# A change to a kernel

A Trainium2 kernel in Tile. Each change is traced through the code before it is run; then its result is given, and at the end why.

## The inputs

From the reference program:

~~~python
D_MODEL = 1024
BATCH = 1
SEQ = 2048
DEPTH = 2
N_MIXERS = 2
EPS = 1e-6
SSM_EXPAND = 2
SSM_D_INNER = SSM_EXPAND * D_MODEL
SSM_HEAD_DIM = 64
SSM_HEADS = SSM_D_INNER // SSM_HEAD_DIM
SSM_GROUPS = 8
SSM_HEADS_PER_GROUP = SSM_HEADS // SSM_GROUPS
SSM_STATE = 128
SSM_CONV = 4
SSM_CHUNK = 128
SSM_BC_DIM = SSM_GROUPS * SSM_STATE
SSM_CONV_DIM = SSM_D_INNER + 2 * SSM_BC_DIM
SSM_IN_DIM = SSM_D_INNER + SSM_CONV_DIM + SSM_HEADS
ATT_HEAD_DIM = 64
ATT_Q_HEADS = D_MODEL // ATT_HEAD_DIM
ATT_KV_HEADS = 4
ATT_GQA = ATT_Q_HEADS // ATT_KV_HEADS
ATT_WIDTH = ATT_Q_HEADS * ATT_HEAD_DIM
ATT_KV_WIDTH = ATT_KV_HEADS * ATT_HEAD_DIM
ATT_IN_DIM = 2 * ATT_WIDTH + 2 * ATT_KV_WIDTH
WINDOW = 128
ATT_BLOCK = 128
ROPE_THETA = 500000.0
ROPE_DIM = ATT_HEAD_DIM // 4
N_SSM_LAYERS = (DEPTH + 1) // 2
N_ATT_LAYERS = DEPTH // 2
kernel_name = "hybrid_ssd_swa_sink_trunk"
_drawn_inputs = setup_inputs
def setup_inputs(seed: int = 0) -> dict:
    key = jax.random.key(seed)
    ks = jax.random.split(key, 16)
    f32 = jnp.float32
    nS, nA = N_SSM_LAYERS, N_ATT_LAYERS
    x = jax.random.normal(ks[0], (BATCH, SEQ, D_MODEL), f32)
    positions = jnp.broadcast_to(jnp.arange(SEQ, dtype=jnp.int32), (BATCH, SEQ))
    pre_norm = 1.0 + 0.1 * jax.random.normal(ks[1], (DEPTH, D_MODEL), f32)
    post_norm = 1.0 + 0.1 * jax.random.normal(ks[2], (DEPTH, D_MODEL), f32)
    ssm_w_in = jax.random.normal(ks[3], (nS, D_MODEL, SSM_IN_DIM), f32) * D_MODEL ** -0.5
    ssm_conv_w = jax.random.normal(ks[4], (nS, SSM_CONV, SSM_CONV_DIM), f32) * SSM_CONV ** -0.5
    ssm_conv_b = 0.02 * jax.random.normal(ks[5], (nS, SSM_CONV_DIM), f32)
    dt0 = jnp.exp(jax.random.uniform(ks[6], (nS, SSM_HEADS), f32)
                  * (np.log(0.1) - np.log(0.001)) + np.log(0.001)).astype(f32)
    ssm_dt_bias = dt0 + jnp.log(-jnp.expm1(-dt0))
    ssm_a_log = jnp.log(jax.random.uniform(ks[7], (nS, SSM_HEADS), f32, 1.0, 16.0))
    ssm_d = 1.0 + 0.1 * jax.random.normal(ks[8], (nS, SSM_HEADS), f32)
    ssm_gate_norm = 1.0 + 0.1 * jax.random.normal(ks[9], (nS, SSM_D_INNER), f32)
    ssm_w_out = jax.random.normal(ks[10], (nS, SSM_D_INNER, D_MODEL), f32) * SSM_D_INNER ** -0.5
    att_w_in = jax.random.normal(ks[11], (nA, D_MODEL, ATT_IN_DIM), f32) * D_MODEL ** -0.5
    att_sinks = 0.5 * jax.random.normal(ks[12], (nA, ATT_Q_HEADS), f32)
    att_w_out = jax.random.normal(ks[13], (nA, ATT_WIDTH, D_MODEL), f32) * ATT_WIDTH ** -0.5
    return {"x": x, "positions": positions, "pre_norm": pre_norm, "post_norm": post_norm,
            "ssm_w_in": ssm_w_in, "ssm_conv_w": ssm_conv_w, "ssm_conv_b": ssm_conv_b,
            "ssm_dt_bias": ssm_dt_bias, "ssm_a_log": ssm_a_log, "ssm_d": ssm_d,
            "ssm_gate_norm": ssm_gate_norm, "ssm_w_out": ssm_w_out,
            "att_w_in": att_w_in, "att_sinks": att_sinks, "att_w_out": att_w_out}
def setup_inputs(seed=0):
    import zlib
    import numpy as np
    out = dict(_drawn_inputs(seed))
    spreads = {}
    factors = {'att_sinks': 8.0}
    for name, (base, spread) in spreads.items():
        noise = np.random.default_rng([zlib.crc32(name.encode()), seed]).standard_normal(out[name].shape)
        drawn = base * np.exp(spread * noise) if base else spread * noise
        out[name] = __import__('jax').numpy.asarray(drawn.astype(out[name].dtype))
    for name, factor in factors.items():
        out[name] = (out[name] * factor).astype(out[name].dtype)
    return out
~~~

## The kernel

This version passes the check below. Parts that the changes do not touch are left out, as marked.

~~~python
import math
from contextlib import ExitStack
import numpy as np
import concourse.bass as bass
import concourse.tile as tile
from concourse import mybir
from concourse._compat import with_exitstack
from concourse.masks import make_identity
F32 = mybir.dt.float32
F32R = mybir.dt.float32r
I32 = mybir.dt.int32
U32 = mybir.dt.uint32
# ... lines 13 to 17 left out
P = 128
T = 2048
D = 1024
KD = D // P
DI = 2048
NG = 8
NH = 32
BLK = 512
EPS = 1e-6
# ... lines 27 to 33 left out
def drain(g):
    for _ in g:
        pass
def interleave(main, cost, side, n_side):
    done, at = 0, 0.0
    for w in main:
        at += w
        want = min(n_side, int(at * n_side / cost))
        while done < want:
            next(side, None)
            done += 1
    drain(side)
class Trunk:
    def __init__(self, tc, io, out):
        self.tc = tc
        self.nc = tc.nc
        self.io = io
        self.out = out
    def consts(self, pool):
        nc = self.nc
        self.ident = pool.tile([P, P], F32, name="ident")
        make_identity(nc, self.ident)
        self.identr = pool.tile([P, P], F32R, name="identr")
        nc.vector.tensor_copy(self.identr, self.ident)
        self.ones = pool.tile([P, P], F32, name="ones")
        nc.gpsimd.memset(self.ones, 1.0)
        self.triu = pool.tile([P, P], F32, name="triu")
        nc.gpsimd.affine_select(self.triu, self.ones, pattern=[[1, P]], compare_op=ALU.is_ge,
# ... lines 62 to 64 left out
    def rsqrt(self, out, ss, scale, eps, eng_scale=None):
        nc = self.nc
        nc.vector.tensor_scalar(out, ss, scale, eps, ALU.mult, ALU.add)
        nc.gpsimd.tensor_tensor(out, out, self.mhalf, ALU.pow)
    def mm3(self, ps, sh, sl, mh, ml, first, last):
        nc = self.nc
        nc.tensor.matmul(ps, sh, mh, start=first, stop=False)
        nc.tensor.matmul(ps, sh, ml, start=False, stop=False)
        nc.tensor.matmul(ps, sl, mh, start=False, stop=last)
    def prep(self, src, b, wn, hs, rss=None):
        nc = self.nc
# ... lines 76 to 98 stand in the diff
                nc.vector.tensor_tensor(lv, pt, hv.bitcast(F32), ALU.subtract)
            yield 3.0
    def split_w(self, src, cols):
        nc = self.nc
        kt = src.shape[0] // P
        raw = self.wp.tile([P, kt, cols], F32, tag="wr", name="wraw")
        nc.sync.dma_start(raw, src.rearrange("(k p) c -> p k c", p=P))
        hi = self.wp.tile([P, kt, cols], F32R, tag="wh", name="whi")
        nc.scalar.activation(hi, raw, AF.Copy)
        lo = self.wp.tile([P, kt, cols], F32R, tag="wl", name="wlo")
        nc.gpsimd.tensor_tensor(lo, raw, hi.bitcast(F32), ALU.subtract)
        return hi, lo
    def rope_tables(self, wp):
        nc = self.nc
        NT = T // P
        pi = wp.tile([NT, P], I32, name="posi")
        nc.sync.dma_start(pi, self.io["positions"][0].rearrange("(i p) -> i p", p=P))
        pf = wp.tile([NT, P], F32, name="posf")
        nc.vector.tensor_copy(pf, pi)
        pt = self.tp.tile([P, NT], F32, tag="tr", name="pt")
        nc.tensor.transpose(pt, pf, self.ident[0:NT, 0:NT])
        ang = wp.tile([P, NT, 8], F32, name="ang")
        for j in range(8):
            nc.vector.tensor_scalar(ang[:, :, j], pt, float(np.float32(500000.0 ** (-j / 8.0))), None, ALU.mult)
# ... lines 123 to 125 left out
        nc.vector.tensor_scalar(n, n, magic, None, ALU.add)
        nc.vector.tensor_scalar(n, n, magic, None, ALU.subtract)
        nh = wp.tile([P, NT, 8], F32, name="rnh")
        nc.vector.tensor_scalar(nh, n, 1.0 / 4096, None, ALU.mult)
        nc.vector.tensor_scalar(nh, nh, magic, None, ALU.add)
        nc.vector.tensor_scalar(nh, nh, magic, None, ALU.subtract)
        nc.vector.tensor_scalar(nh, nh, 4096.0, None, ALU.mult)
        nc.vector.tensor_tensor(n, n, nh, ALU.subtract)
        left, parts = 2 * math.pi, []
        for bits in (9, 21):
            c = math.floor(left * 2.0 ** bits) / 2.0 ** bits
            parts.append(c)
            left -= c
        parts.append(float(np.float32(left)))
        for c in parts:
            for m in (nh, n):
                nc.vector.scalar_tensor_tensor(ang, m, -c, ang, ALU.mult, ALU.add)
# ... lines 143 to 147 left out
        nc.vector.tensor_scalar(n, n, -1.0, math.pi / 2, ALU.mult, ALU.add)
        nc.scalar.activation(self.cs2[:, :, 0:8], n, AF.Sin)
        nc.vector.tensor_copy(self.cs2[:, :, 8:16], self.cs2[:, :, 0:8])
        nc.scalar.activation(self.junk[:, 0:8], n[:, 0, :], AF.Tanh)
    def out_load(self, pool, tag, w_out, k0, scale):
        nc = self.nc
        hi = pool.tile([P, 4, D], F32R, tag=tag, name="oh")
# ... lines 155 to 161 stand in the diff
            nc.vector.scalar_tensor_tensor(lo[:, j, :], raw, sc, hi[:, j, :].bitcast(F32), ALU.mult, ALU.subtract)
        return hi, lo
    def out_piece(self, st, ws, src, i, k0, nk, kt, gated):
        nc = self.nc
        ts = slice(i * P, (i + 1) * P)
        yr = self.wp.tile([P, nk, P], F32, tag="wr", name="yr")
        nc.sync.dma_start(yr, src[k0 * P:(k0 + nk) * P, ts].rearrange("(k p) t -> p k t", p=P))
        yh = self.wp.tile([P, nk, P], F32R, tag="wh", name="yh")
        nc.scalar.activation(yh, yr, AF.Copy)
        yl = self.wp.tile([P, nk, P], F32R, tag="wl", name="yl")
        nc.gpsimd.tensor_tensor(yl, yr, yh.bitcast(F32), ALU.subtract)
        if gated:
# ... lines 174 to 180 stand in the diff
        for k in range(nk):
            hi, lo = ws[(k0 + k) // 4]
            j = (k0 + k) % 4
            for m, (y, w) in enumerate(((yh, hi), (yh, lo), (yl, hi))):
                for h in range(2):
                    nc.tensor.matmul(st["u"][h], y[:, k, :], w[:, j, 512 * h:512 * h + 512],
                                     start=k0 + k == 0 and m == 0, stop=k0 + k == kt - 1 and m == 2)
            yield 1.3
    def out_finish(self, st, i, xin, xout, pw, gated, rs=None):
        nc = self.nc
# ... lines 191 to 197 stand in the diff
            nc.scalar.activation(self.junk[:, 512 * h:512 * h + 512], st["u"][h], AF.Square, accum_out=s2[:, h:h + 1])
        q = small("q")
        nc.vector.tensor_tensor(q, s2[:, 0:1], s2[:, 1:2], ALU.add)
# ... lines 201 to 209 stand in the diff
            nc.vector.tensor_tensor(q, q, r1, ALU.mult)
            self.rsqrt(s, q, 1.0 / D, EPS)
# ... lines 212 to 218 stand in the diff
            nc.vector.tensor_tensor(xt[:, hs], v[:, hs], xt[:, hs], ALU.add)
            nc.sync.dma_start(xout[ts, hs], xt[:, hs])
        if rs is not None:
            ss = small("ss")
            nc.scalar.activation(self.junk, xt, AF.Square, accum_out=ss)
            self.rsqrt(rs, ss, 1.0 / D, EPS)
    def att(self, ctx, x1, oT, wn, rs1, hs0, wout, sts):
        nc, io = self.nc, self.io
        w_in = io["att_w_in"][0]
        KO, VO, GO = QW, QW + KVW, QW + 2 * KVW
        if True:
            wp = self.pool(ctx, "c_w", 2)
            cp = self.pool(ctx, "c_c")
            ap = self.pool(ctx, "c_a", 2)
            cpp = self.pool(ctx, "c_p", 1, space=PSUM)
            nsink = cp.tile([P, 16], F32, name="nsink")
            nc.sync.dma_start(nsink, io["att_sinks"][0].partition_broadcast(P))
            nc.vector.tensor_scalar(nsink, nsink, -1.0, None, ALU.mult)
            tril = cp.tile([P, P], F32, name="tril")
            nc.gpsimd.affine_select(tril, self.ones, pattern=[[-1, P]], compare_op=ALU.is_ge,
                                    fill=0.0, base=0, channel_multiplier=1)
            mprev = cp.tile([P, P], F32, name="mprev")
            nc.vector.tensor_tensor(mprev, self.ones, self.triu, ALU.subtract)
            tmask = tril.bitcast(U32).unsqueeze(1).to_broadcast([P, 2, P])
            ksave = [cp.tile([P, 2, P], F32R, name=f"ksave{n}") for n in range(4)]
            vsave = [cp.tile([P, 64], F32, name=f"vsave{n}") for n in range(4)]
            NS = 64
            S = [dict() for _ in range(NS)]
            gates = {}
            hss = {}
            def load_qkv(kv):
                ws = []
                for k in range(KD):
                    raw = wp.tile([P, 384], F32, tag="qr", name="qr", bufs=4)
                    rows = slice(k * P, (k + 1) * P)
                    nc.sync.dma_start(raw[:, 0:256], w_in[rows, 256 * kv:256 * kv + 256])
                    nc.sync.dma_start(raw[:, 256:320], w_in[rows, KO + 64 * kv:KO + 64 * kv + 64])
                    nc.sync.dma_start(raw[:, 320:384], w_in[rows, VO + 64 * kv:VO + 64 * kv + 64])
                    hi = wp.tile([P, 384], F32R, tag="qh", name="qh", bufs=10)
                    nc.scalar.activation(hi, raw, AF.Copy)
# ... lines 259 to 274 left out
            def proj(n, ws, hs):
                hf, kv, i = n // 32, n // 8 % 4, n % 8
# ... lines 277 to 306 left out
            def stage_a(n):
                hf, kv, i = n // 32, n // 8 % 4, n % 8
                qs, ks = S[n]["qs"], S[n]["ks"]
                tq = self.tp.tile([P, 4, P], F32, tag="tr", name="tq")
# ... lines 311 to 331 left out
            def stage_b(n):
                hf, kv, i = n // 32, n // 8 % 4, n % 8
                first = hf == 0 and i == 0
# ... lines 335 to 358 left out
                for r in range(4):
                    nc.scalar.activation(s[:, r, :], s[:, r, :], AF.Exp, bias=nm[:, r:r + 1], scale=0.125,
                                         accum_out=ds[:, r:r + 1])
# ... lines 362 to 365 left out
            def stage_c(n):
                hf, kv, i = n // 32, n // 8 % 4, n % 8
                p = S[n]["p"]
                tt = self.tp.tile([P, 4, P], F32, tag="tr", name="tt")
# ... lines 370 to 374 left out
                if not (hf == 0 and i == 0):
# ... lines 376 to 378 left out
            def stage_d(n):
                hf, kv, i = n // 32, n // 8 % 4, n % 8
# ... lines 381 to 383 left out
                if pp is not None:
                    vp = S[n - 1]["vt"] if i else vsave[kv]
                pv = pc.rearrange("p (a e) i -> p e a i", e=2)
                for e in range(2):
                    nc.tensor.matmul(ot[64 * e:64 * e + 64], vt, pv[:, e], start=True, stop=pp is None)
                if pp is not None:
# ... lines 390 to 400 left out
                if i % 2 == 1:
                    t0 = (8 * hf + i - 1) * P
                    nc.sync.dma_start(
                        oT[256 * kv:256 * kv + 256, t0:t0 + 2 * P].rearrange("(a p) t -> p a t", p=P), og)
            def lagged(f, n):
                if 0 <= n < NS:
                    f(n)
            gate = iter(())
            head = iter(())
            hs = hs0
            for n in range(NS + 3):
# ... lines 412 to 420 stand in the diff
                        ws = load_qkv(kv)
                    if i % 4 == 0:
                        drain(gate)
# ... lines 424 to 434 stand in the diff
                    def heads():
                        for j in range(2):
                            yield from self.out_piece(sts[j], wout, oT, j, 0, 4, KD, False)
                    head = heads()
                def part(last=False):
                    next(pr, None)
                    next(gate, None)
                    next(head, None)
                    if n % 4 != 3:
                        next(gate, None) if not last else None
# ... lines 445 to 459 stand in the diff
        def bcast(ap, n, name):
            t = pool.tile([P, n], F32, name=name)
            nc.sync.dma_start(t, ap.partition_broadcast(P))
            return t
        self.abc = bcast(io["ssm_a_log"][0], NH, "abc")
        nc.scalar.activation(self.abc, self.abc, AF.Exp)
        nc.vector.tensor_scalar(self.abc, self.abc, -1.0, None, ALU.mult)
        self.dtb = bcast(io["ssm_dt_bias"][0], NH, "dtb")
        d = bcast(io["ssm_d"][0], NH, "dall")
        self.dch = pool.tile([P, NH // 2], F32, name="dch")
        d2 = d.rearrange("p (t two) -> p t two", two=2)
        nc.vector.tensor_copy(self.dch[0:64], d2[0:64, :, 0])
# ... lines 472 to 478 stand in the diff
        pt = self.tp.tile([P, P], F32, tag="tr", name="pt")
        nc.tensor.transpose(pt, rw, self.ident)
        nc.vector.tensor_scalar(self.cw.rearrange("p k t -> p (k t)"), pt, 0.5, None, ALU.mult)
        pt = self.tp.tile([P, 32], F32, tag="tr", name="pt")
        nc.tensor.transpose(pt, rb, self.ident[0:32, 0:32])
        nc.vector.tensor_scalar(self.cb, pt, 0.5, None, ALU.mult)
        nc.sync.dma_start(rg, io["ssm_gate_norm"][0].rearrange("(t p) -> t p", p=P))
        pt = self.tp.tile([P, 16], F32, tag="tr", name="pt")
        nc.tensor.transpose(pt, rg, self.ident[0:16, 0:16])
        nc.vector.tensor_scalar(self.gn, pt, 0.5, None, ALU.mult)
        self.halo = pool.tile([P, 32, 3], F32, name="halo")
        self.hsave = [pool.tile([P, 256], F32, name=f"hsave{g}") for g in range(NG)]
    def dt_proj(self, pool, hs, tabs, atd):
        nc, io = self.nc, self.io
        raw = self.wp.tile([P, KD, NH], F32, tag="wr", name="dtraw")
        nc.sync.dma_start(raw, io["ssm_w_in"][0][:, DTOFF:DTOFF + NH].rearrange("(k p) c -> p k c", p=P))
        ws = self.wp.tile([P, KD, 2, NH], F32R, tag="wh", name="dtw")
        nc.scalar.activation(ws[:, :, 0, :], raw, AF.Copy)
        nc.gpsimd.tensor_tensor(ws[:, :, 1, :], raw, ws[:, :, 0, :].bitcast(F32), ALU.subtract)
        tps = self.tp.tile([P, 8, 2, NH], F32, tag="tr", name="tps")
        for s in range(2):
            ps = self.pp.tile([2 * NH, BLK], F32, tag="pj", name="ps")
            for k in range(KD):
# ... lines 502 to 513 stand in the diff
        vf = tmp[:, 0, :]
        u = tmp[:, 1, :]
        nc.scalar.activation(u, vf, AF.Abs)
        nc.scalar.activation(u, u, AF.Exp, scale=-1.0)
        s = tmp[:, 2, :]
        nc.vector.tensor_scalar(s, u, 2.0, None, ALU.add)
        yield
        nc.vector.reciprocal(s, s)
        yield
        nc.vector.tensor_tensor(s, s, u, ALU.mult)
        q = tmp[:, 3, :]
# ... lines 525 to 528 left out
        for c in cs[1:]:
            yield
            nc.vector.scalar_tensor_tensor(r, r, c, q, ALU.add, ALU.mult)
        nc.vector.scalar_tensor_tensor(r, r, 2.0, s, ALU.add, ALU.mult)
        yield "tables"
        dt = pool.tile([P, 8, NH], F32, tag="dt", name="dt", bufs=1)
        dtf = dt.rearrange("p c h -> p (c h)")
        nc.vector.scalar_tensor_tensor(dtf, vf, 0.0, r, ALU.max, ALU.add)
        a = v
        nc.vector.tensor_tensor(a, dt, self.abc.unsqueeze(1).to_broadcast([P, 8, NH]), ALU.mult)
        acp = self.pp.tile([P, 256], F32, tag="pj", name="acp")
        nc.tensor.matmul(acp, self.triu, vf, start=True, stop=True)
        acs = pool.tile([P, 8, NH], F32, tag="acs", name="acs", bufs=1)
        acsf = acs.rearrange("p c h -> p (c h)")
        nc.vector.tensor_copy(acsf, acp)
        tot = self.pp.tile([P, 256], F32, tag="pj", name="tot")
        nc.tensor.matmul(tot, self.ones, vf, start=True, stop=True)
        cd = pool.tile([P, 8, NH], F32, tag="cd", name="cd", bufs=1)
        nc.scalar.activation(cd.rearrange("p c h -> p (c h)"), tot, AF.Exp)
        w2 = pool.tile([P, 8, NH], F32, tag="w2", name="w2", bufs=1)
        w2f = w2.rearrange("p c h -> p (c h)")
        nc.vector.tensor_tensor(w2f, tot, acsf, ALU.subtract)
# ... lines 551 to 566 stand in the diff
                "x0": (XOFF + 2 * g * P, 2 * g), "x1": (XOFF + (2 * g + 1) * P, 2 * g + 1),
                "z0": (2 * g * P, None), "z1": ((2 * g + 1) * P, None)}
        order = [(n, s) for n in plan for s in range(2)]
# ... lines 570 to 579 stand in the diff
                yield from preps[1]
            col, ct = plan[name]
# ... lines 582 to 595 stand in the diff
                nc.vector.scalar_tensor_tensor(zz, zz, 1.0, ps, ALU.add, ALU.mult)
                res[name, s] = zz
                continue
            raw = ap.tile([P, 3 + BLK], F32, tag="raw", name="raw", bufs=2)
            if hf == 0 and s == 0:
                nc.vector.memset(raw[:, 0:3], 0.0)
            else:
                nc.vector.tensor_copy(raw[:, 0:3], self.halo[:, ct, :])
            nc.scalar.activation(raw[:, 3:3 + BLK], ps, AF.Copy)
            if not (hf == 1 and s == 1):
                nc.vector.tensor_copy(self.halo[:, ct, :], raw[:, BLK:BLK + 3])
            acc = ap.tile([P, BLK], F32, tag="cacc", name="acc", bufs=2)
            nc.scalar.activation(acc, ps, AF.Identity, bias=self.cb[:, ct:ct + 1],
                                 scale=self.cw[:, 3, ct:ct + 1])
            for j in range(3):
                nc.vector.scalar_tensor_tensor(acc, raw[:, j:j + BLK], self.cw[:, j, ct:ct + 1],
                                               acc, ALU.mult, ALU.add)
            sx = ap.tile([P, BLK], F32, tag=name, name="sx", bufs=4 if name in ("B", "C") else 3)
            nc.scalar.activation(sx, acc, AF.Tanh)
            nc.vector.scalar_tensor_tensor(sx, sx, 1.0, acc, ALU.add, ALU.mult)
            res[name, s] = sx
    def ssm_scan(self, sp, yp, tabs, hf, g, res, yT):
        nc = self.nc
        dt, acs, cd, w2, atd = (tabs[k] for k in ("dt", "acs", "cd", "w2", "atd"))
        hprev = self.hsave[g] if hf else None
        ysb = None
        abs_ = []
        def load(c):
            ab = sp.tile([P, 4, P], F32, tag="ab", name="ab", bufs=3)
            j = c * 8 + g
            nc.sync.dma_start(ab.rearrange("p r l -> p (r l)"), atd[j].partition_broadcast(P))
            abs_.append(ab)
        def stage1(c):
            ab = abs_[c]
            s, o = divmod(c, 4)
            sl = slice(o * P, (o + 1) * P)
            x0, x1, Bt, Ct = (res[n, s] for n in ("x0", "x1", "B", "C"))
            pt = self.tp.tile([P, 4, P], F32, tag="tr", name="pt")
            nc.tensor.transpose(pt[:, 0, :], x0[:, sl], self.ident)
            nc.tensor.transpose(pt[:, 1, :], x1[:, sl], self.ident)
            nc.tensor.transpose(pt[:, 2, :], Bt[:, sl], self.ident)
            nc.tensor.matmul(pt[:, 3, :], Bt[:, sl], Ct[:, sl], start=True, stop=True)
            xv = pt[:, 0:2, :].rearrange("p a (h d) -> p (a h) d", d=64)
# ... lines 639 to 649 stand in the diff
            for r in range(4):
                nc.scalar.activation(dec[:, r, :], ab[:, r, :], AF.Relu, scale=-1.0,
                                     bias=acs[:, c, 4 * g + r:4 * g + r + 1])
            ce = None
            if not (hf == 0 and c == 0):
                ce = ab
                nc.scalar.activation(ce, ab, AF.Exp)
# ... lines 657 to 669 stand in the diff
            elif not (hf == 1 and c == 7):
                hb = cd[:, c, 4 * g:4 * g + 4].unsqueeze(2).to_broadcast([P, 4, 64])
                hd = sp.tile([P, 4, 64], F32, tag="hd", name="hd", bufs=1)
                nc.gpsimd.tensor_tensor(hd, hprev.rearrange("p (h d) -> p h d", d=64), hb, ALU.mult)
                nc.vector.tensor_tensor(hn, hd.rearrange("p h d -> p (h d)"), sps, ALU.add)
            yt = yp.tile([P, 2, P], F32, tag="y", name="yt", bufs=2)
            for pr in range(2):
                for e in range(2):
                    r = 2 * pr + e
                    nc.tensor.matmul(yt[64 * e:64 * e + 64, pr, :], xd[:, r, :], dec[:, r, :],
                                     start=True, stop=ce is None)
                if ce is not None:
                    for e in range(2):
                        r = 2 * pr + e
                        nc.tensor.matmul(yt[64 * e:64 * e + 64, pr, :], hprev[:, 64 * r:64 * r + 64], ce[:, r, :],
                                         start=False, stop=True)
            for pr in range(2):
                xx = res[f"x{pr}", s]
                yv = ysb[:, pr, (o % 2) * P:(o % 2) * P + P]
                nc.vector.scalar_tensor_tensor(yv, xx[:, sl], self.dch[:, 2 * g + pr:2 * g + pr + 1],
                                               yt[:, pr, :], ALU.mult, ALU.add)
                nc.gpsimd.tensor_tensor(yv, yv, res[f"z{pr}", s][:, sl], ALU.mult)
            return hn
        load(0)
        load(1)
        st = stage1(0)
        yield
        for c in range(8):
            s, o = divmod(c, 4)
            if o % 2 == 0:
                ysb = sp.tile([P, 2, 2 * P], F32, tag="ysb", name="ysb")
            if c < 6:
                load(c + 2)
            nxt = stage1(c + 1) if c < 7 else None
            yield
            hprev = stage2(c, st, hprev, ysb)
            st = nxt
            if o % 2 == 1:
                t0 = (8 * hf + c - 1) * P
                nc.sync.dma_start(
                    yT[2 * g * P:(2 * g + 2) * P, t0:t0 + 2 * P].rearrange("(a p) t -> p a t", p=P), ysb)
            yield
    def pool(self, ctx, name, bufs=1, **kw):
        return ctx.enter_context(self.tc.tile_pool(name=name, bufs=bufs, reuse_waits="tile", **kw))
    def bcast(self, pool, ap, **kw):
        t = pool.tile([P, D], F32, name="bc", **kw)
        self.nc.sync.dma_start(t, ap.partition_broadcast(P))
        return t
    def run(self, ctx):
        tc, nc, io = self.tc, self.nc, self.io
        dp = ctx.enter_context(tc.tile_pool(name="scratch", bufs=1, space=DRAM))
        yT = dp.tile([DI, T], F32, name="yT")
        x1 = dp.tile([T, D], F32, name="x1")
        atds = [dp.tile([64, 512], F32, name=f"atd{hf}") for hf in range(2)]
        oT = dp.tile([D, T], F32, name="oT")
# ... lines 725 to 731 stand in the diff
        self.tp = self.pool(ctx, "tp", 1, space=PSUM)
        self.consts(cp)
        self.junk = cp.tile([P, D], mybir.dt.bfloat16, name="junk")
# ... lines 735 to 771 stand in the diff
        wn = self.bcast(cp, io["pre_norm"][1], tag="wn")
        rs1 = cp.tile([P, T // P], F32, name="rs1")
        hs = []
        with ExitStack() as bctx:
            bp = self.pool(bctx, "b_w", 4)
            bc = self.pool(bctx, "b_c")
            ws += [self.out_load(bp, "bw", w_out, 8 + 4 * j, scale) for j in range(2)]
            pw = self.bcast(bc, io["post_norm"][0])
            for i in range(T // P):
                if i > 1:
# ... lines 782 to 788 stand in the diff
                if i == 2:
                    self.rope_tables(bc)
        ws, sts = [], [dict() for _ in range(T // P)]
        with ExitStack() as cctx:
            self.att(cctx, x1, oT, wn, rs1, hs, ws, sts)
        with ExitStack() as dctx:
            dc = self.pool(dctx, "d_c")
            pw = self.bcast(dc, io["post_norm"][1])
            for i in range(T // P):
                for k0 in (0, 4):
                    if i < 2 and k0 == 0:
                        continue
                    drain(self.out_piece(sts[i], ws, oT, i, k0, 4, KD, False))
                self.out_finish(sts[i], i, x1, self.out, pw, False)
def trunk(tc, io, out):
    t = Trunk(tc, io, out)
    with ExitStack() as ctx:
        t.run(ctx)
_INS = ["x", "positions", "pre_norm", "post_norm", "ssm_w_in", "ssm_conv_w", "ssm_conv_b", "ssm_dt_bias",
        "ssm_a_log", "ssm_d", "ssm_gate_norm", "ssm_w_out", "att_w_in", "att_sinks", "att_w_out"]
def kernel(**inputs):
# ... lines 810 to 812 left out
    arrays, io = {}, {}
    for name in _INS:
        a = np.ascontiguousarray(inputs[name])
        arrays[f"in_{name}"] = a
        io[name] = nc.dram_tensor(f"in_{name}", a.shape, mybir.dt.from_np(a.dtype), kind="ExternalInput").ap()
    out = nc.dram_tensor("out_x", (1, T, D), F32, kind="ExternalOutput").ap()
    with tile.TileContext(nc) as tc:
        trunk(tc, io, out[0])
    r = run_bass_kernel_spmd(nc, [arrays], core_ids=[0])
    return r.results[0]["out_x"]
~~~

## The check

Each version is built for the chip and then run in the instruction-level simulator with its race detector on. The run must end, and the outputs must be finite and agree with the reference within bounds. A version can fail by a data race, a semaphore race, a deadlock, NaN or inf, wrong values, a read of memory that it has not written, or a refusal by the build. The simulator fills memory that was never written with NaN and refuses most reads of bytes that still belong to an earlier tile. Tile gives a tile its slot at its first write; tiles of one tag take their slots in the order in which the code first writes them, while other ready work may be reordered; a deadlock over slots is found when the kernel is built.

## Change 1, to the kernel above

~~~diff
--- before.py
+++ after.py
@@ -76,23 +76,39 @@
         hi = self.big.tile([P, KD, BLK], F32R, tag="big", name="hi")
         lo = self.big.tile([P, KD, BLK], F32R, tag="big", name="lo")
         hs.append((hi, lo))
-        for i in range(BLK // P):
-            xt = self.px.tile([P, D], F32, tag="px", name="xt", bufs=3)
-            nc.sync.dma_start(xt, src[b * BLK + i * P:b * BLK + (i + 1) * P, :])
-            xn = self.px.tile([P, D], F32, tag="pn", name="xn")
-            if rss is None:
-                ss = self.px.tile([P, 1], F32, tag="pss", name="ss")
-                nc.scalar.activation(self.junk, xt, AF.Square, accum_out=ss)
-                rs = self.px.tile([P, 1], F32, tag="prs", name="rs")
-                self.rsqrt(rs, ss, 1.0 / D, EPS)
-            else:
-                rs = rss[:, 4 * b + i:4 * b + i + 1]
-            nc.vector.scalar_tensor_tensor(xn, xt, rs, wn, ALU.mult, ALU.mult)
+        n = BLK // P
+        xts, rs = [], []
+        def load(i):
+            if i < n:
+                xt = self.px.tile([P, D], F32, tag="px", name="xt")
+                nc.sync.dma_start(xt, src[b * BLK + i * P:b * BLK + (i + 1) * P, :])
+                xts.append(xt)
+        def stats(i):
+            if i >= n:
+                return
+            if rss is not None:
+                rs.append(rss[:, 4 * b + i:4 * b + i + 1])
+                return
+            ss = self.sm.tile([P, 1], F32, tag="pss", name="ss", bufs=4)
+            nc.scalar.activation(self.junk, xts[i], AF.Square, accum_out=ss)
+            rs.append(self.sm.tile([P, 1], F32, tag="prs", name="rs", bufs=4))
+            self.rsqrt(rs[i], ss, 1.0 / D, EPS)
+        load(0)
+        wn = wn() if callable(wn) else wn
+        load(1)
+        load(2)
+        yield 0.0
+        stats(0)
+        for i in range(n):
+            load(i + 3)
+            stats(i + 1)
+            xt = xts[i]
+            nc.vector.scalar_tensor_tensor(xt, xt, rs[i], wn, ALU.mult, ALU.mult)
             for h in range(2):
                 pool = self.pp if h else self.tp
                 pt = pool.tile([P, 4, P], F32, tag="pj" if h else "tr", name="pt")
                 for k in range(4):
-                    nc.tensor.transpose(pt[:, k, :], xn[:, (4 * h + k) * P:(4 * h + k + 1) * P], self.ident)
+                    nc.tensor.transpose(pt[:, k, :], xt[:, (4 * h + k) * P:(4 * h + k + 1) * P], self.ident)
                 hv = hi[:, 4 * h:4 * h + 4, i * P:(i + 1) * P]
                 lv = lo[:, 4 * h:4 * h + 4, i * P:(i + 1) * P]
                 nc.scalar.activation(hv, pt, AF.Copy)
@@ -155,7 +171,7 @@
         lo = pool.tile([P, 4, D], F32R, tag=tag, name="ol")
         for j in range(4):
             k = k0 + j
-            raw = self.px.tile([P, D], F32, tag="px", name="oraw", bufs=3)
+            raw = self.px.tile([P, D], F32, tag="px", name="oraw")
             nc.sync.dma_start(raw, w_out[k * P:(k + 1) * P, :])
             sc = scale(k)
             nc.scalar.activation(hi[:, j, :], raw, AF.Copy, scale=sc)
@@ -174,7 +190,9 @@
             nc.scalar.activation(yr, yr, AF.Square, scale=0.5)
             red = self.sm.tile([P, P], F32, tag="red", name="red", bufs=3)
             nc.vector.reduce_sum(red, yr.rearrange("p k t -> p t k"), axis=AX.X)
-            st.setdefault("red", []).append(red)
+            if "red" in st:
+                nc.vector.tensor_tensor(red, red, st["red"], ALU.add)
+            st["red"] = red
         yield 0.0
         if k0 == 0:
             st["u"] = [self.pp.tile([P, 512], F32, tag="pj", name="u") for _ in range(2)]
@@ -191,7 +209,7 @@
         ts = slice(i * P, (i + 1) * P)
         def small(name):
             return self.sm.tile([P, 1], F32, tag=name, name=name, bufs=2)
-        xt = self.px.tile([P, D], F32, tag="px", name="xt", bufs=3)
+        xt = self.px.tile([P, D], F32, tag="px", name="xt")
         nc.sync.dma_start(xt, xin[ts, :])
         s2 = self.sm.tile([P, 2], F32, tag="s2", name="s2", bufs=2)
         for h in range(2):
@@ -201,9 +219,7 @@
         s = small("s")
         if gated:
             sy = self.tp.tile([P, 1], F32, tag="tr", name="sy")
-            n = len(st["red"])
-            for j, red in enumerate(st["red"]):
-                nc.tensor.matmul(sy, red, self.ones[:, 0:1], start=j == 0, stop=j == n - 1)
+            nc.tensor.matmul(sy, st["red"], self.ones[:, 0:1], start=True, stop=True)
             r1 = small("r1")
             self.rsqrt(r1, sy, 1.0 / DI, EPS)
             nc.vector.tensor_tensor(q, q, r1, ALU.mult)
@@ -212,7 +228,7 @@
             nc.vector.tensor_tensor(s, s, r1, ALU.mult)
         else:
             self.rsqrt(s, q, 1.0 / D, EPS)
-        v = self.px.tile([P, D], F32, tag="pn", name="v")
+        v = self.px.tile([P, D], F32, tag="px", name="v")
         for h in range(2):
             hs = slice(512 * h, 512 * h + 512)
             nc.vector.scalar_tensor_tensor(v[:, hs], st["u"][h], s, pw[:, hs], ALU.mult, ALU.mult)
@@ -412,9 +428,18 @@
                 pr = iter(())
                 if n < NS:
                     hf, kv, i = n // 32, n // 8 % 4, n % 8
+                    if n == 28:
+                        hs2 = []
+                        pre = self.prep(x1, 2, wn, hs2, rs1)
+                        next(pre)
+                    if 28 <= n < 32:
+                        next(pre)
                     if n == 32:
-                        hs = []
-                        drain(self.prep(x1, 2, wn, hs, rs1))
+                        drain(pre)
+                        hs = hs2
+                    if n % 32 == 0:
+                        pre = self.prep(x1, 2 * hf + 1, wn, hs, rs1)
+                        next(pre)
                     if i == 0:
                         wg = [self.split_w(w_in[:, GO + 256 * kv + P * c:GO + 256 * kv + P * c + P], P)
                               for c in range(2)]
@@ -424,11 +449,10 @@
                         gate = gate_mm(kv, i // 4, hs, wg)
                         if n % 32 == 0:
                             drain(gate)
-                            pre = self.prep(x1, 2 * hf + 1, wn, hs, rs1)
                     if n % 32 < 4:
                         next(pre)
                     pr = proj(n, ws, hs)
-                if n == NS - 3:
+                if n == NS - 4:
                     wout.append(self.out_load(self.big, "big", io["att_w_out"][0], 0, lambda k: 0.5))
                 if n == NS:
                     wout.append(self.out_load(self.big, "big", io["att_w_out"][0], 4, lambda k: 0.5))
@@ -445,15 +469,15 @@
                     if last:
                         drain(pr)
                 part()
+                lagged(stage_c, n - 3)
+                lagged(stage_b, n - 2)
                 part()
+                part()
+                lagged(stage_d, n - 3)
                 lagged(stage_a, n - 1)
-                lagged(stage_d, n - 3)
-                part()
                 part(True)
                 if n % 4 == 2:
                     drain(gate)
-                lagged(stage_c, n - 2)
-                lagged(stage_b, n - 1)
             drain(head)
     def ssm_consts(self, pool):
         nc, io = self.nc, self.io
@@ -472,7 +496,7 @@
         nc.vector.tensor_copy(self.dch[64:P], d2[64:P, :, 1])
         self.cw = pool.tile([P, 4, 32], F32, name="cw")
         self.cb = pool.tile([P, 32], F32, name="cb")
-        rows = self.px.tile([P, 8, P], F32, tag="px", name="rows", bufs=3)
+        rows = self.px.tile([P, 8, P], F32, tag="px", name="rows")
         rw, rb, rg = rows[:, 0, :], rows[0:32, 1, :], rows[0:16, 2, :]
         nc.sync.dma_start(rw, io["ssm_conv_w"][0].rearrange("k (t p) -> (k t) p", p=P))
         nc.sync.dma_start(rb, io["ssm_conv_b"][0].rearrange("(t p) -> t p", p=P))
@@ -502,12 +526,12 @@
                 for m, h in enumerate(hs[s]):
                     nc.tensor.matmul(ps, ws[:, k, :, :].rearrange("p a h -> p (a h)"), h[:, k, :],
                                      start=k == 0 and m == 0, stop=k == KD - 1 and m == 1)
-            cm = self.px.tile([P, D], F32, tag="px", name="cm", bufs=3)[0:2 * NH, 0:BLK]
+            cm = self.px.tile([P, D], F32, tag="px", name="cm")[0:2 * NH, 0:BLK]
             nc.vector.tensor_copy(cm, ps)
             for c in range(4):
                 nc.tensor.transpose(tps[:, 4 * s + c, :, :].rearrange("p a h -> p (a h)"),
                                     cm[:, c * P:(c + 1) * P], self.ident[0:2 * NH, 0:2 * NH])
-        tmp = self.px.tile([P, 4, 256], F32, tag="px", name="tmp", bufs=3)
+        tmp = self.px.tile([P, 4, 256], F32, tag="px", name="tmp")
         v = tmp[:, 0, :].rearrange("p (c h) -> p c h", h=NH)
         nc.vector.tensor_tensor(v, tps[:, :, 0, :], self.dtb.unsqueeze(1).to_broadcast([P, 8, NH]), ALU.add)
         nc.vector.tensor_tensor(v, v, tps[:, :, 1, :], ALU.add)
@@ -551,16 +575,16 @@
         nc.vector.tensor_scalar(w2f, w2f, 0.0, None, ALU.min)
         nc.scalar.activation(w2f, w2f, AF.Exp)
         nc.vector.tensor_tensor(w2f, w2f, dtf, ALU.mult)
-        a4 = self.px.tile([P, 4, 64], F32, tag="px", name="a4", bufs=3)
+        a4 = self.px.tile([P, 4, 64], F32, tag="px", name="a4")
         nc.vector.tensor_copy(a4, acs.rearrange("p c (g r) -> p r (c g)", r=4))
         tps = self.pp.tile([64, 4, P], F32, tag="pj", name="tps")
         for r in range(4):
             nc.tensor.transpose(tps[:, r, :], a4[:, r, :], self.ident)
-        at = self.px.tile([P, D], F32, tag="px", name="at", bufs=3)[0:64, 0:512]
+        at = self.px.tile([P, D], F32, tag="px", name="at")[0:64, 0:512]
         nc.vector.tensor_copy(at, tps.rearrange("p r l -> p (r l)"))
         nc.sync.dma_start(atd, at)
         tabs.update(dt=dt, acs=acs, cd=cd, w2=w2, atd=atd)
-    def ssm_proj(self, ap, hs, hf, g, res, preps, dtg):
+    def ssm_proj(self, ap, hs, hf, g, res, preps, dtg, tail, start):
         nc = self.nc
         w_in = self.io["ssm_w_in"][0]
         plan = {"B": (BOFF + g * P, 16 + g), "C": (COFF + g * P, 24 + g),
@@ -570,10 +594,12 @@
         if preps:
             yield from preps[0]
             order[0:4] = [("B", 0), ("C", 0), ("B", 1), ("C", 1)]
+        if tail:
+            order[8:12] = [("z0", 0), ("z1", 0), ("z0", 1), ("z1", 1)]
         ws = {}
         dt_done = False
         for at, (name, s) in enumerate(order):
-            if preps and at < 2:
+            if preps and 0 < at < 2:
                 for _ in range(2):
                     yield next(preps[1])
             if preps and at == 2:
@@ -582,14 +608,20 @@
             if s == 0:
                 ws[name] = self.split_w(w_in[:, col:col + P], P)
             wh, wl = ws[name]
+            if at == 0 and preps:
+                next(preps[1])
             hi, lo = hs[s]
             ps = self.pp.tile([P, BLK], F32, tag="pj", name="ps")
             for k in range(KD):
                 self.mm3(ps, wh[:, k, :], wl[:, k, :], hi[:, k, :], lo[:, k, :], k == 0, k == KD - 1)
                 if k % 2 == 1:
                     yield 1.3
+                    if tail and at > 9:
+                        next(tail, None)
                     if dtg and at > 4 and not dt_done:
                         dt_done = next(dtg, None) == "tables"
+            if start and at == 0:
+                start()
             if ct is None:
                 zz = ap.tile([P, BLK], F32, tag=name, name="zz", bufs=3)
                 nc.scalar.activation(zz, ps, AF.Tanh, scale=0.5)
@@ -639,11 +671,18 @@
             xd = sp.tile([P, 4, 64], F32, tag="xd", name="xd")
             hb = dt[:, c, 4 * g:4 * g + 4].unsqueeze(2).to_broadcast([P, 4, 64])
             nc.vector.tensor_tensor(xd, xv, hb, ALU.mult)
-            xw = sp.tile([P, 4, 64], F32, tag="xw", name="xw")
+            xw = sp.tile([P, 4, 64], F32, tag="xw", name="xw", bufs=1)
             hb = w2[:, c, 4 * g:4 * g + 4].unsqueeze(2).to_broadcast([P, 4, 64])
             nc.vector.tensor_tensor(xw, xv, hb, ALU.mult)
-            bt = sp.tile([P, P], F32, tag="bt", name="bt")
-            nc.scalar.activation(bt, pt[:, 2, :], AF.Copy)
+            xf = xw.rearrange("p h d -> p (h d)")
+            xh = sp.tile([P, 256], F32R, tag="xh", name="xh")
+            nc.scalar.activation(xh, xf, AF.Copy)
+            xl = sp.tile([P, 256], F32R, tag="xl", name="xl")
+            nc.gpsimd.tensor_tensor(xl, xf, xh.bitcast(F32), ALU.subtract)
+            bh = sp.tile([P, P], F32R, tag="bh", name="bh")
+            nc.scalar.activation(bh, pt[:, 2, :], AF.Copy)
+            bl = sp.tile([P, P], F32R, tag="bl", name="bl")
+            nc.vector.tensor_tensor(bl, pt[:, 2, :], bh.bitcast(F32), ALU.subtract)
             cbm = sp.tile([P, P], F32, tag="cbm", name="cbm")
             nc.vector.tensor_tensor(cbm, pt[:, 3, :], self.triu, ALU.mult)
             dec = sp.tile([P, 4, P], F32, tag="dec", name="dec")
@@ -657,13 +696,13 @@
                 nc.gpsimd.tensor_tensor(ce, ce, Ct[:, sl].unsqueeze(1).to_broadcast([P, 4, P]), ALU.mult)
             nc.scalar.activation(dec, dec, AF.Exp, scale=-1.0)
             nc.vector.tensor_tensor(dec, dec, cbm.unsqueeze(1).to_broadcast([P, 4, P]), ALU.mult)
-            return xd, xw, bt, dec, ce
+            return xd, (bh, bl, xh, xl), dec, ce
         def stage2(c, st, hprev, ysb):
             s, o = divmod(c, 4)
             sl = slice(o * P, (o + 1) * P)
-            xd, xw, bt, dec, ce = st
+            xd, bx, dec, ce = st
             sps = yp.tile([P, 256], F32, tag="st", name="sps")
-            nc.tensor.matmul(sps, bt, xw.rearrange("p h d -> p (h d)"), start=True, stop=True)
+            self.mm3(sps, *bx, True, True)
             hn = self.hsave[g] if (hf == 0 and c == 7) else sp.tile([P, 256], F32, tag="hst", name="hn")
             if hprev is None:
                 nc.vector.tensor_copy(hn, sps)
@@ -725,7 +764,7 @@
         x = io["x"][0]
         cp = self.pool(ctx, "consts")
         self.big = self.pool(ctx, "big", 4)
-        self.px = self.pool(ctx, "px", 2)
+        self.px = self.pool(ctx, "px", 5)
         self.wp = self.pool(ctx, "wp", 2)
         self.sm = self.pool(ctx, "sm", 2)
         self.pp = self.pool(ctx, "pp", 4, space=PSUM)
@@ -735,37 +774,48 @@
         self.gn = cp.tile([P, 16], F32, name="gn")
         self.cs2 = cp.tile([P, T // P, 16], F32, name="cs2")
         self.sn2 = cp.tile([P, T // P, 16], F32, name="sn2")
-        wn = self.bcast(cp, io["pre_norm"][0], tag="wn")
         with ExitStack() as actx:
             ac = self.pool(actx, "a_c")
             ap = self.pool(actx, "a_a", 2)
             sp = self.pool(actx, "a_s", 2)
             yp = self.pool(actx, "a_p", 1, space=PSUM)
             side = iter(())
+            def wn():
+                return self.bcast(cp, io["pre_norm"][0], tag="wn")
+            w_out = io["ssm_w_out"][0]
+            sts = [dict() for _ in range(T // P)]
+            ws, hnext = [], []
+            pieces = [self.out_piece(sts[i], ws, yT, i, 0, 8, 16, True) for i in range(2)]
+            def scale(k):
+                return self.gn[:, k:k + 1]
+            def first():
+                next(pieces[0])
+                yield
+                ws.append(self.out_load(self.big, "big", w_out, 0, scale))
             for hf in range(2):
-                hs, tabs = [], {}
+                tabs = {}
+                hs, hnext = hnext, []
                 for g in range(NG):
                     res = {}
-                    preps, dtg = None, None
+                    preps, dtg, tail = None, None, None
                     if g == 0:
-                        preps = [self.prep(x, 2 * hf + s, wn, hs) for s in range(2)]
+                        preps = [self.prep(x, s, wn, hs) if hf == 0 and s == 0 else iter(()) if s == 0
+                                 else self.prep(x, 2 * hf + s, wn, hs) for s in range(2)]
                         dtg = self.dt_proj(ac, hs, tabs, atds[hf])
                     if hf == 0 and g == 0:
                         drain(preps[0])
-                        self.ssm_consts(ac)
-                    interleave(self.ssm_proj(ap, hs, hf, g, res, preps, dtg), 58 if g else 46, side, 17)
+                    start = (lambda: self.ssm_consts(ac)) if hf == 0 and g == 0 else None
+                    if g == NG - 1:
+                        tail = self.prep(x, 2, wn, hnext) if hf == 0 else first()
+                    interleave(self.ssm_proj(ap, hs, hf, g, res, preps, dtg, tail, start), 58 if g else 46, side, 17)
                     if dtg:
                         drain(dtg)
+                    if tail:
+                        drain(tail)
                     side = self.ssm_scan(sp, yp, tabs, hf, g, res, yT)
-            w_out = io["ssm_w_out"][0]
-            scale = lambda k: self.gn[:, k:k + 1]
-            sts = [dict() for _ in range(T // P)]
-            ws = []
             def head():
-                pieces = [self.out_piece(sts[i], ws, yT, i, 0, 8, 16, True) for i in range(2)]
-                for j in range(2):
-                    next(pieces[j])
-                    ws.append(self.out_load(self.big, "big", w_out, 4 * j, scale))
+                next(pieces[1])
+                ws.append(self.out_load(self.big, "big", w_out, 4, scale))
                 for p in pieces:
                     yield from p
             interleave(head(), 13, side, 17)
@@ -782,7 +832,7 @@
                     drain(self.out_piece(sts[i], ws, yT, i, 0, 8, 16, True))
                 tail = self.out_piece(sts[i], ws, yT, i, 8, 8, 16, True)
                 if i == T // P - 1:
-                    interleave(tail, 10, self.prep(x1, 0, wn, hs, rs1), 4)
+                    interleave(tail, 10, self.prep(x1, 0, wn, hs, rs1), 5)
                 else:
                     drain(tail)
                 self.out_finish(sts[i], i, x, x1, pw, True, rs1[:, i:i + 1])
~~~

### Trace

1. Hunks in order.
- `prep`: `xt` (tag `px`) is scaled in place, tag `pn` is gone, `wn` may be callable, and there are five yields instead of four. `pss`/`prs` move to `sm` with 4 bufs.
- `out_load`, `out_finish`, `ssm_consts`, `dt_proj`: `px` tiles take the pool default.
- `out_piece`: `red` is accumulated, so `sy` needs one matmul.
- `att`: block 2 is prepared from n=28, the first `out_load` moves to n=60, and stages b and c run one trip later.
- `ssm_proj`: `tail` and `start` are added, with a new z order.
- `ssm_scan`: split operands `xh`, `xl`, `bh`, `bl` are added, and `xw` goes to bufs=1.
- `run`: `px` goes from 2 to 5 bufs. `wn()`, `first()` and `hnext` are new, and the side count is 5.

2. `prep` by hand, n=4. The first `next` loads 0, 1, 2 and yields 0.0. Trip 0 does load(3) and stats(1), trip 1 does stats(2), and trip 3 loads nothing and `stats(4)` returns. At most four `px` tiles are live, out of five slots. `stats(i)` squares `xts[i]` before the in-place multiply, and Tile orders both. `rs[i]` is appended before `rsqrt` uses it.

3. Does `wn()` reuse its single slot while an older `wn` is needed? Calls come from block 0 (drained at once), block 1 (drained at `at == 2`), block 2 (`drain(tail)`) and block 3. Each call follows the last use of the one before, so no cycle forms.

4. Is anything read from `ssm_consts` before `start()`? At hf=0, g=0, `start()` runs after the first matmul group and before `self.cb[:, ct:ct + 1]`. `dt_proj` starts at `at > 4`. Its `rows` is a fourth `px` tile beside three held by block 1. The names exist in time.

5. `hs[1]` at g=0: `next(preps[1])` at `at == 0` appends it. `at == 1` takes two steps and `at == 2` drains the rest before `hi, lo = hs[s]` with s=1. For hf=1, `hs` already holds block 2, and `iter(())` stands for `preps[0]`.

6. Tail at g=7. The z order is z0/0, z1/0, z0/1, z1/1, so `hs[0]` is last read at `at == 9` and the tail runs from 10. Block 2's `hi`/`lo` can take those `big` slots. At hf=1, `first()` writes `yh` while z0's `wh` still has matmuls k=2..7 to come. Those matmuls need nothing from `yh`, so the slot is released. `yT` rows 0..1023, columns 0..127 were stored at hf=0 by groups 0..3. `pieces[1]` follows z1's last use. `u` tiles take 2+2 of four `pj` banks, and the scan uses no `pj`.

7. `red`: 0a and 1a are live, 0b is the third, and 0a is released by the add. Bufs 3 suffices. The sum over both halves equals the old two-matmul accumulation.

8. Scan operands: `bx` is (`bh`, `bl`, `xh`, `xl`) and `mm3` takes (sh, sl, mh, ml), giving bh·xh + bh·xl + bl·xh. GpSimd reads only SBUF (`xf`, `xh`), and the PSUM operand `pt[:, 2, :]` goes to ScalarE and VectorE. Two bufs cover stage1(c+1) before stage2(c). `xw` dies inside stage1.

9. Attention. At n=28 two steps run, then one each at 29, 30 and 31. Writing block 2's `hi` needs `hs[0]` free: the projections at 28..31 use the second block, and the gate over the first was drained at n=26 by `if n % 4 == 2`. At n=32 and n=0 one `next` plus four complete the other block before i=4. At n=60 the first block has been read last at 59. Stages: b(m) at trip m+2, c(m) at m+3 before b(m+1), d(m) after c(m). a(m+1) still follows b(m). The last trip, 66, serves 63. The bufs of these stage tiles are in left-out lines.

10. Phase B: the drained k0=0 piece of i=15 frees the `big` weights before `prep(x1, 0, ...)` writes there. Five side steps match five yields.

11. Space while `actx` is open. Growth in `a_s` is `xh` 2048 + `xl` 2048 + `bh` 1024 + `bl` 1024, minus 1024 of `xw` and 1024 of `bt`: +4096 bytes. `px` stays at 3·4096 + 2·4096 = 20480. The total must be formed.
- `consts`: ident, identr, ones, triu 2048; junk 2048; cs2 and sn2 2048; gn 64; wn 4096: 10304, without `mhalf` and `rs1`.
- `big`: 4·16384 = 65536. `px`: 20480. `wp`: 3 tags·2·4096 = 24576.
- `sm`: red 1536, small ones apart.
- `a_c`: abc, dtb, dall 384; dch 64; cw 512; cb 128; halo 384; hsave 8192; dt, acs, cd, w2 4096: 13760.
- `a_a`: B and C 16384; x0, x1, z0, z1 24576; raw 2·2060 = 4120; cacc 4096: 49176.
- `a_s`: ab 6144, xd 2048, xw 1024, xh 2048, xl 2048, bh 1024, bl 1024, cbm 1024, dec 4096, hst 2048, hd 1024, ysb 4096: 27648.

12. Running sum: 10304, 75840, 96320, 120896, 122432, 136192, 185368, 213016. The Trainium skill's SBUF page gives 224 KiB active less 16 KiB of descriptor scratch on trn2, which is 212992 bytes. The sum is 24 over before padding and the omitted tiles. With 32-byte padding, raw adds 40, pss and prs 256, mhalf and rs1 about 96, and the small `sm` tags about 320, for about 213730. That is some 740 over.

13. Does the earlier version fit by the same count? Its `a_s` is 4096 smaller and its small tiles slightly fewer, so it comes to about 209500, which fits. The added 4096 is more than the slack of about 3400. The construction of `nc` is in left-out lines, so a smaller scratch there cannot be excluded.

14. Weighing. The orders, slots and indices traced above close. The one count that does not close is SBUF in the first phase, where the four double-buffered split tiles push the pools past 208 KiB. That would be met at build time, before any run. The forecast is a refusal for lack of space. The margin is thin and rests on the scratch being the full 16 KiB.

Verdict before the run: the build refuses it (chance of passing: 40 in 100).

### Result

The version was refused by the build.

~~~text
ValueError: Not enough space for pool "a_s" with 27 kb per partition, max_allocated=0 in MemoryType.SB. There was 26.125 kb per partition left
  Pool allocated at kernel.py:752
  line 870, in kernel: trunk(tc, io, out[0])
  line 855, in trunk: with ExitStack() as ctx:
~~~

## Trying a fix

Steps 11 to 14 found this: the 27 kb of `a_s` are their 27648 bytes, against 26.125 kb, or 26752, left. A repair must supply 896 bytes. `xw` and `hd`, equal in shape and never needed together, can share one slot, which supplies 1024.

~~~diff
--- before.py
+++ after.py
@@ -709,5 +709,5 @@
             elif not (hf == 1 and c == 7):
                 hb = cd[:, c, 4 * g:4 * g + 4].unsqueeze(2).to_broadcast([P, 4, 64])
-                hd = sp.tile([P, 4, 64], F32, tag="hd", name="hd", bufs=1)
+                hd = sp.tile([P, 4, 64], F32, tag="xw", name="hd", bufs=1)
                 nc.gpsimd.tensor_tensor(hd, hprev.rearrange("p (h d) -> p h d", d=64), hb, ALU.mult)
                 nc.vector.tensor_tensor(hn, hd.rearrange("p h d -> p (h d)"), sps, ALU.add)
~~~

`a_s` becomes 26624 bytes, 128 below what was left. `xw` is last read in `stage1`, by the writes of `xh` and `xl`, and `hd` by the add into `hn`, so each wait on the shared slot points to earlier code and no cycle forms. The split operands keep two slots. The remaining risk is a later pool, likely `c_a` or `c_w`, whose space the larger `sm` reduces, or a fault this refusal hid. Chance of passing: 79 in 100.

The patched version passed the check.

The run confirms that one slot for `xw` and `hd` brings `a_s` within the space, that no later pool falls short, and that no deadlock or second fault shows; the patched version was not run on a chip. The patch cures the fault. It gives up overlap: `xw` of a later trip waits for the add into `hn`. One buffer for `ysb`, freeing 2048 bytes, is another place, untested. The forecast's remark on `c_a` and `c_w` guessed at left-out lines.

## Why change 1 failed

The pools open together must fit in one partition: by the Trainium skill's SBUF page, 224 KiB less 16 KiB of descriptor scratch. In pools like these, without `offset=`, every buffer of every tag counts, whether or not its tiles are live at once. Before the change `a_s` took 23552 bytes, because `bt` and the unsplit `xw` went straight into the state matmul.

On a chip. The build refuses this version, so no program exists and nothing reaches a chip.

The trace in hindsight. Step 11 decided it, together with step 12's total. Step 12 put the excess at "some 740 over" as an estimate; the shortage was 896 bytes. Step 13 estimated the earlier slack at about 3400. From the message it is 3200 bytes, or 3328 once the smaller buffering of `pss` and `prs` is counted. Its doubt about a smaller scratch is settled, since the space left matches a 208 KiB limit. Step 9 rested in part on left-out lines for the stage tiles' buffers. The refusal left the order and slot steps untested; the patched version then passed with those lines unchanged, which agrees with them.

To carry over. When a change adds tiles or buffers in a nearly full SBUF, as split operands do, add up every pool open at that point in bytes per partition, buffers and padding included. Compare the sum with 208 KiB before tracing order.
